# A change to a kernel

A Trainium2 kernel in Tile. Each change is traced through the code before it is run; then its result is given, and at the end why.

## The inputs

From the reference program:

~~~python
D_MODEL = 1024
BATCH = 1
SEQ = 512
DEPTH = 1
SSD_INNER = D_MODEL
SSD_HEAD_DIM = 64
SSD_HEADS = SSD_INNER // SSD_HEAD_DIM
SSD_GROUPS = 4
SSD_STATE = 128
SSD_CHUNK = 128
SSD_CONV = 4
SSD_BC = SSD_GROUPS * SSD_STATE
SSD_CONV_CH = SSD_INNER + 2 * SSD_BC
DT_MIN = 0.001
DT_MAX = 0.1
ATT_HEAD_DIM = 64
ATT_HEADS = D_MODEL // 128
ATT_INNER = ATT_HEADS * ATT_HEAD_DIM
Q_BLOCK = 128
N_GROUPS = 4
EXPERTS_PER_GROUP = 4
N_EXPERTS = N_GROUPS * EXPERTS_PER_GROUP
TOP_K = 2
EXPERT_FF = D_MODEL // 2
IN_SIZES = (SSD_INNER, SSD_CONV_CH, SSD_HEADS, ATT_INNER, ATT_INNER, ATT_INNER, ATT_HEADS, D_MODEL, D_MODEL)
N_IN = sum(IN_SIZES)
N_MOD = 6
DEEPNORM_ALPHA = (2 * DEPTH) ** 0.25
DEEPNORM_BETA = (8 * DEPTH) ** -0.25
LN_EPS = 1e-5
kernel_name = 'hybrid_ssd_fox_hmoe_deepnorm_adaln'
~~~

The reference program's inputs, by name, type and shape:

~~~text
x: float32 [1, 512, 1024]
c: float32 [1, 1024]
w_mod: float32 [1, 1024, 6144]
b_mod: float32 [1, 6144]
w_in: float32 [1, 1024, 6680]
conv_w: float32 [1, 4, 2048]
conv_b: float32 [1, 2048]
dt_bias: float32 [1, 16]
a_log: float32 [1, 16]
d_skip: float32 [1, 16]
ssd_norm_w: float32 [1, 1024]
forget_b: float32 [1, 8]
w_ssd_o: float32 [1, 1024, 1024]
w_att_o: float32 [1, 512, 1024]
w_o: float32 [1, 1024, 1024]
ln1_g: float32 [1, 1024]
ln1_b: float32 [1, 1024]
w_router_group: float32 [1, 1024, 4]
b_router_group: float32 [1, 4]
w_router_expert: float32 [1, 1024, 16]
b_router_expert: float32 [1, 16]
w_gate: float32 [1, 16, 1024, 512]
w_up: float32 [1, 16, 1024, 512]
w_down: float32 [1, 16, 512, 1024]
ln2_g: float32 [1, 1024]
ln2_b: float32 [1, 1024]
~~~

## The kernel

This version passes the check below. Parts that the changes do not touch are left out, as marked.

~~~python
from contextlib import ExitStack, contextmanager
import concourse.bass as bass
import concourse.tile as tile
from concourse import mybir
from concourse.bass import ds
from concourse.masks import make_identity
from concourse._compat import with_exitstack
F32 = mybir.dt.float32
F32R = mybir.dt.float32r
BF16 = mybir.dt.bfloat16
I32 = mybir.dt.int32
AF = mybir.ActivationFunctionType
ALU = mybir.AluOpType
AX = mybir.AxisListType
P = 128
S = 512
D = 1024
NT = S // P
KT = D // P
FF = 512
NE = 16
ALPHA = 2.0 ** 0.25
EPS = 1e-5
NEG = -1.0e30
BIG = 32768.0
UNIT = 512
EVAC = 400
DUE = 8, 4, 4
H = P // 2
INL = 3
MAXO = 10
class Chunk:
    def __init__(self, mem, tl, u0, n):
        self.mem, self.tl, self.u0, self.n = mem, tl, u0, n
        self.ap = mem.tiles[tl][:, u0 * UNIT:(u0 + n) * UNIT]
    def v(self, *dims):
        n = 1
        for d in dims:
            n *= d
        a = self.ap[:, :n]
        if len(dims) == 1:
            return a
        if len(dims) == 2:
            return a.rearrange("p (a b) -> p a b", b=dims[1])
        return a.rearrange("p (a b c) -> p a b c", b=dims[1], c=dims[2])
    def free(self):
        self.mem.free(self)
class Mem:
    def __init__(self, pool, name, n_units, dtype, per_tile=4, tags=()):
        self.tiles, self.state, self.clock, self.name, self.kept, self.packed = [], [], 0, name, 0, False
        while n_units > 0:
            n = min(per_tile, n_units)
            kw = dict(tag=tags[len(self.tiles)], bufs=1) if len(self.tiles) < len(tags) else {}
            self.tiles.append(pool.tile([P, n * UNIT], dtype, name=f"{name}{len(self.tiles)}", **kw))
            self.state.append([0] * n)
            n_units -= n
    def room(self, n, reserve=0):
        if sum(x is not None for st in self.state for x in st) < n + reserve:
            return False
        return any(None not in st[u:u + n] for st in self.state for u in range(0, len(st) - n + 1, n))
    def alloc(self, n):
        best = None
        for t, st in enumerate(self.state):
            for u in range(0, len(st) - n + 1, n):
                run = st[u:u + n]
                if None in run:
                    continue
                key = (n < 4 and t < self.kept, self.packed and None not in st, max(run), t, u)
                if best is None or key < best:
                    best = key
        if best is None:
            raise RuntimeError(f"{self.name}: no room for {n} units: {self.state}")
        t, u = best[-2:]
        for i in range(u, u + n):
            self.state[t][i] = None
        return Chunk(self, t, u, n)
    def free(self, ch):
        self.clock += 1
        for i in range(ch.u0, ch.u0 + ch.n):
            assert self.state[ch.tl][i] is None
            self.state[ch.tl][i] = self.clock
class Banks:
    def __init__(self, tiles):
        self.tiles, self.i = tiles, 0
    def get(self):
        self.i += 1
        return self.tiles[(self.i - 1) % len(self.tiles)]
@with_exitstack
def hybrid_layer(ctx: ExitStack, tc: tile.TileContext, A, out):
    nc = tc.nc
    cp = ctx.enter_context(tc.tile_pool(name="cp", bufs=1))
    psp = ctx.enter_context(tc.tile_pool(name="psp", bufs=1, space=bass.MemoryType.PSUM))
    banks = [psp.tile([P, 512], F32, name=f"bank{i}") for i in range(8)]
# ... lines 94 to 96 left out
    FM = Mem(cp, "fm", 52, F32)
    RM = Mem(cp, "rm", 48, F32R, tags=[f"both{n}" for n in range(12)])
# ... lines 99 to 104 left out
    def row_bcast(src, n, off=0):
        return bass.AP(tensor=src.tensor, offset=src.offset + off, ap=[[0, P], [1, n]])
# ... lines 107 to 121 left out
    def load_wdf():
        nc.sync.dma_start(wdf[:, :, 0:16], w_in_k[:, :, 3072:3088])
        nc.sync.dma_start(wdf[:, :, 16:24], w_in_k[:, :, 4624:4632])
    w_mod_k = w_mod.rearrange("(k p) n -> p k n", p=P)
    def mod_load(c0):
        raw = FM.alloc(4)
        nc.sync.dma_start(raw.v(KT, 256), w_mod_k[:, :, c0:c0 + 256])
        return raw
    def mod_pair(j, kh):
        raw = FM.alloc(4)
        for t, c0 in enumerate((D, 0)):
            nc.sync.dma_start(raw.v(4, 512)[:, :, t * 256:(t + 1) * 256],
                              w_mod_k[:, 4 * kh:4 * kh + 4, c0 + j * 256:c0 + (j + 1) * 256])
        return raw
    mod0 = [mod_pair(0, kh) for kh in range(2)]
    ident = cp.tile([P, P], F32, name="ident")
    make_identity(nc, ident)
    itf = cp.tile([P, P], F32, name="itf")
    nc.gpsimd.iota(itf, pattern=[[1, P]], base=0, channel_multiplier=0, allow_small_or_imprecise_dtypes=True)
    pcol = cp.tile([P, 1], F32, name="pcol")
    nc.gpsimd.iota(pcol, pattern=[[1, 1]], base=0, channel_multiplier=1, allow_small_or_imprecise_dtypes=True)
    tri = cp.tile([P, P], F32, name="tri")
    nc.vector.tensor_scalar(tri, itf, pcol, None, op0=ALU.is_ge)
    negm = cp.tile([P, P], F32, name="negm")
    nc.vector.tensor_scalar(negm, itf, pcol, NEG, op0=ALU.is_gt, op1=ALU.mult)
    ones = cp.tile([P, P], F32, name="ones")
    nc.vector.memset(ones, 1.0)
    epsc = cp.tile([P, 1], F32, name="epsc")
    nc.vector.memset(epsc, EPS)
    bias24 = cp.tile([P, 24], F32, name="bias24")
    nc.gpsimd.dma_start(bias24[:, 0:16], row_bcast(A["dt_bias"], 16))
    nc.gpsimd.dma_start(bias24[:, 16:24], row_bcast(A["forget_b"], 8))
    nega = cp.tile([P, 16], F32, name="nega")
    nc.gpsimd.dma_start(nega, row_bcast(A["a_log"], 16))
    dsr = cp.tile([P, 16], F32, name="dsr")
    nc.gpsimd.dma_start(dsr, row_bcast(A["d_skip"], 16))
    dsk = cp.tile([P, 8], F32, name="dsk")
# ... lines 159 to 161 left out
    cols = cp.tile([P, 112], F32, name="cols")
    colp = tr.get()
    nc.tensor.transpose(colp[:, 0:8], rc, ident[0:8, 0:8])
    nc.vector.tensor_copy(cols[:, 0:8], colp[:, 0:8])
    ctan = cp.tile([P, KT], F32, name="ctan")
    nc.scalar.activation(ctan, cols[:, 0:8], AF.Tanh, scale=0.5)
    cact = cp.tile([P, KT], F32, name="cact")
    nc.vector.scalar_tensor_tensor(cact, ctan, 1.0, cols[:, 0:8], op0=ALU.add, op1=ALU.mult)
    nc.vector.tensor_scalar(cact, cact, 0.5, None, op0=ALU.mult)
    colp = tr.get()
    nc.tensor.transpose(colp[:, 0:104], rw, ident[0:104, 0:104])
    nc.vector.tensor_copy(cols[:, 8:24], colp[:, 0:16])
    nc.vector.tensor_scalar(cols[:, 24:112], colp[:, 16:104], 0.5, None, op0=ALU.mult)
    rwc.free()
    def ln_stats(src, name):
        st = cp.tile([P, 2, 6], F32, name=f"st_{name}")
        mv = cp.tile([P, 4], F32, name=f"mv_{name}")
        for hf in range(2):
            nc.vector.bn_stats(st[:, hf, :], src[:, hf * 512:(hf + 1) * 512])
        nc.vector.bn_aggr(mv[:, 0:2], st)
        nc.scalar.activation(mv[:, 2:3], mv[:, 1:2], AF.Sqrt, bias=epsc)
        nc.vector.reciprocal(mv[:, 2:3], mv[:, 2:3])
        return mv
# ... lines 185 to 189 left out
    def split(hi, lo, src):
        ins = nc.scalar.copy(hi, src)
        nc.vector.tensor_tensor(lo, src, hi.bitcast(F32), op=ALU.subtract)
        return ins
    class Stream:
        def __init__(self):
            self.raws, self.parts, self.raw_of = [], [], {}
            self.nload = self.nsplit = self.ntake = 0
            self.load_ahead, self.split_ahead = 3, 2
        def add(self, units, loads, parts):
            for n, part in enumerate(parts):
                self.parts.append((len(self.raws), n == len(parts) - 1) + part)
            self.raws.append((units, loads))
        def load(self, upto, must):
            while self.nload < len(self.raws) and self.nload <= upto:
                units, loads = self.raws[self.nload]
                if self.nload > must and not FM.room(units):
                    return
                raw = FM.alloc(units)
                loads(raw)
                self.raw_of[self.nload] = raw
                self.nload += 1
        def pump(self):
            pos = self.ntake
            while True:
                if self.nsplit < len(self.parts):
                    at = self.parts[self.nsplit][0]
                    self.load(at + self.load_ahead, at if self.nsplit <= pos else -1)
                if self.nsplit >= len(self.parts) or self.nsplit > pos + self.split_ahead:
                    return
                r, last, units, view, shape = self.parts[self.nsplit]
                if r >= self.nload or (self.nsplit > pos and not RM.room(2 * units)):
                    return
                hi = RM.alloc(units)
                if self.nsplit > pos and not RM.room(units):
                    hi.free()
                    return
                lo = RM.alloc(units)
                hv, lv = hi.v(*shape), lo.v(*shape)
                with tc.issue_after(normed.ins):
                    split(hv, lv, view(self.raw_of[r]))
                if last:
# ... lines 232 to 234 left out
        def take(self):
            self.pump()
            self.ntake += 1
            r = self.parts[self.ntake - 1][1:]
            self.parts[self.ntake - 1] = (self.parts[self.ntake - 1][0],)
            return r
# ... lines 241 to 244 left out
        def loads(raw):
            r = raw.v(k_tiles, n * P)
            j = 0
            while j < n:
                m = 1
                while j + m < n and offs[j + m] == offs[j] + m * P:
                    m += 1
                ws.issued = nc.sync.dma_start(r[:, :, j * P:(j + m) * P], wk[:, :, offs[j]:offs[j] + m * P])
                j += m
        def view(j):
            return lambda raw: raw.v(k_tiles, n * P)[:, :, j * P:(j + 1) * P]
        u = k_tiles * P // UNIT
        ws.add(u * n, loads, [(u, view(j), (k_tiles, P)) for j in range(n)])
    def rows_of(w, k0, nk):
        return w.rearrange("(k p) n -> p k n", p=P)[:, k0:k0 + nk, :]
    def add_rows(w, k0, nk, n):
        def loads(raw):
            nc.sync.dma_start(raw.v(nk, n), rows_of(w, k0, nk))
        def view(t):
            return lambda raw: raw.v(2, D)[:, t, :]
        ws.add(4, loads, [(2, view(t), (D,)) for t in range(2)])
# ... lines 266 to 282 left out
    class Experts:
        def __init__(self, experts, raws):
            self.src = []
            for wg_, wu_, wd_ in experts:
                self.src += [(rows_of(w, k0, 4), 4, FF) for k0 in (0, 4) for w in (wg_, wu_)]
                self.src += [(rows_of(wd_, k0, 2), 2, D) for k0 in (0, 2)]
            self.raws, self.nload, self.ndrop = raws, 0, 0
        def load(self):
            while self.nload < len(self.src) and self.nload < self.ndrop + len(self.raws):
                src, nk, n = self.src[self.nload]
                nc.sync.dma_start(self.piece(self.nload).rearrange("p (a b) -> p a b", b=n), src)
                self.nload += 1
        def piece(self, n):
            return self.raws[n % len(self.raws)]
        def up(self, e, k):
            assert self.nload >= 6 * e + 4
            return [self.piece(6 * e + 2 * (k // 4) + n)[:, k % 4 * FF:(k % 4 + 1) * FF] for n in range(2)]
        def down(self, e, k):
            assert self.nload >= 6 * e + 6
            return [self.piece(6 * e + 4 + k // 2)[:, k % 2 * D + n * 512:k % 2 * D + (n + 1) * 512]
                    for n in range(2)]
        def drop(self, n):
            self.ndrop += n
            self.load()
    ew = Experts([(wg_all[e], wu_all[e], wd_all[e]) for e in range(NE)], [])
    modc = cp.tile([P, 16], F32, name="modc")
    def mod_sum(raws, accs):
        for k in range(KT):
            for raw, acc in zip(raws, accs):
                r = raw.v(KT, 256)[:, k, :]
                if k == 0:
                    nc.vector.tensor_scalar(acc, r, cact[:, 0:1], None, op0=ALU.mult)
                else:
                    nc.vector.scalar_tensor_tensor(acc, r, cact[:, k:k + 1], acc, op0=ALU.mult, op1=ALU.add)
        for raw in raws:
            raw.free()
    def mm3(pt, whi, wlo, act, nk, ks=None):
        for k in ks if ks is not None else range(nk):
            ah, al = act[k]
            nc.tensor.matmul(pt, whi[:, k, :], ah.ap, start=(k == 0), stop=False)
            nc.tensor.matmul(pt, whi[:, k, :], al.ap, start=False, stop=False)
            nc.tensor.matmul(pt, wlo[:, k, :], ah.ap, start=False, stop=(k == nk - 1))
    acc6 = banks[0:3] + banks[5:8]
    hT = []
    for j in range(4):
# ... lines 328 to 338 left out
        for t in range(4):
            nc.tensor.matmul(pt[:, t:t + 1], acc.ap[:, t * P:(t + 1) * P], ones[:, 0:1], start=True, stop=True)
        acc.free()
        for t, sc_ in enumerate((1, 0)):
            o = 8 * sc_ + 2 * j
            nc.vector.scalar_tensor_tensor(modc[:, o:o + 2], pt[:, 2 * t:2 * t + 2], float(sc_),
                                           cols[:, 8 + o:10 + o], op0=ALU.add, op1=ALU.add)
        if j == 3:
            load_wdf()
        ws.load(j, -1)
        for k in (2 * j, 2 * j + 1):
            pt = tr.get()
            for i in range(NT):
                nc.tensor.transpose(pt[:, i * P:(i + 1) * P], xts[i].v(D)[:, k * P:(k + 1) * P], ident)
            hi, lo, full = RM.alloc(1), RM.alloc(1), FM.alloc(1)
            nc.scalar.activation(hi.ap, pt, AF.Identity, bias=modc[:, k:k + 1], scale=modc[:, 8 + k:9 + k])
# ... lines 355 to 368 left out
    def proj(act, nk):
        hi, lo, hv, lv = ws.take()
        pt = mm.get()
        mm3(pt, hv, lv, act, nk)
        hi.free()
        lo.free()
        return pt
    hp = ExitStack()
    hp.enter_context(tc.high_priority(100000))
    wdrc = RM.alloc(1)
    wdr = wdrc.v(KT, 48)
# ... lines 380 to 382 left out
    i2 = cp.tile([48, 24], F32, name="i2")
    nc.vector.tensor_tensor(i2, ident[0:48, 0:24], ident[0:48, 24:48], op=ALU.add)
    pt = tr.get()
    for k in range(KT):
# ... lines 387 to 393 left out
    for c in range(NT):
        nc.tensor.matmul(dfp[:, c, :], dfT.ap[0:48, c * P:(c + 1) * P], i2, start=True, stop=True)
    dfT.free()
    smc, r64c = FM.alloc(2), FM.alloc(1)
    sm = {nm: smc.v(10, NT, 24)[:, n] for n, nm in
          enumerate(("pre", "npre", "u", "s", "s2", "pl", "sp", "a24", "tot", "dtoe"))}
    nc.vector.tensor_tensor(sm["pre"], dfp, bias24[:, None, :].to_broadcast([P, NT, 24]), op=ALU.add)
    nc.vector.tensor_scalar(sm["pre"][:, :, 16:24], sm["pre"][:, :, 16:24], -1.0, None, op0=ALU.mult)
# ... lines 402 to 419 left out
    a24f = sm["a24"].rearrange("p c n -> p (c n)")
    nc.tensor.matmul(pt[:, 0:96], tri, a24f, start=True, stop=True)
    nc.tensor.matmul(pt[:, 96:192], ones, a24f, start=True, stop=True)
    cs = pt[:, 0:96].rearrange("p (c n) -> p c n", n=24)
    nc.vector.tensor_copy(sm["tot"].rearrange("p c n -> p (c n)"), pt[:, 96:192])
    r64 = r64c.v(NT, 24)
    nc.vector.tensor_copy(r64, cs)
    fo = cp.tile([P, 8], F32, name="fo")
# ... lines 428 to 440 left out
    for c in range(NT):
        nc.tensor.transpose(pt[0:24, c * P:(c + 1) * P], r64[:, c, :], ident)
    rowsC = FM.alloc(1)
    nc.scalar.copy(rowsC.ap[0:24], pt[0:24])
    nc.gpsimd.dma_start(rowd, rowsC.ap[0:24])
    rowsC.free()
    def row_of(h):
        r = FM.alloc(1)
        nc.gpsimd.dma_start(r.ap, bass.AP(tensor=rowd.tensor, offset=rowd.offset + h * S, ap=[[0, P], [1, S]]))
        return r
    sums_of = {h: row_of(h) for h in range(2)}
    hp.close()
    def conv(pt, j):
        a = FM.alloc(1)
        t = FM.alloc(1)
        with tc.high_priority(EVAC):
            nc.scalar.copy(t.ap, pt)
            nc.scalar.activation(a.ap, pt, AF.Identity, bias=cols[:, 88 + j:89 + j], scale=cols[:, 72 + j:73 + j])
# ... lines 459 to 472 left out
    def proj_in():
        return ready.pop(0) if ready else proj(hT, KT)
    for g in range(4):
# ... lines 476 to 481 left out
        for t in range(2):
            pt = proj_in()
            th, z = FM.alloc(1), FM.alloc(1)
            with tc.high_priority(EVAC):
                nc.scalar.activation(th.ap, pt, AF.Tanh, scale=0.5)
                nc.scalar.copy(z.ap, pt)
# ... lines 488 to 491 left out
        for c in range(NT):
            nc.tensor.matmul(pt[:, c * P:(c + 1) * P], Bc.ap[:, c * P:(c + 1) * P], Cc.ap[:, c * P:(c + 1) * P],
                             start=True, stop=True)
        cbm = FM.alloc(1)
        nc.vector.tensor_tensor(cbm.v(NT, P), pt.rearrange("p (c l) -> p c l", l=P),
                                tri[:, None, :].to_broadcast([P, NT, P]), op=ALU.mult)
        pt = tr.get()
        for c in range(3):
            nc.tensor.transpose(pt[:, c * P:(c + 1) * P], Bc.ap[:, c * P:(c + 1) * P], ident)
        Bt = FM.alloc(1)
        nc.scalar.copy(Bt.ap[:, 0:384], pt[:, 0:384])
# ... lines 503 to 507 left out
        for c2 in range(2):
            pt = tr.get()
            for c in (2 * c2, 2 * c2 + 1):
                for t in range(2):
                    o = (c % 2) * 256 + t * P
                    nc.tensor.transpose(pt[:, o:o + P], xs[t].ap[:, c * P:(c + 1) * P], ident)
            pv = pt.rearrange("p (c h d) -> p c h d", c=2, h=4)
            hsl = slice(4 * g, 4 * g + 4)
# ... lines 516 to 524 left out
        for c in range(3):
            nc.tensor.matmul(pts[c // 2][:, (c % 2) * 256:(c % 2) * 256 + 256], Bt.ap[:, c * P:(c + 1) * P],
                             xde.v(4, 256)[:, c, :], start=True, stop=True)
        Bt.free()
        xde.free()
# ... lines 530 to 536 left out
        for t in range(2):
            j = 2 * g + t
            Ms = []
            E = FM.alloc(1)
            for h in range(2 * j + 2, 2 * j + 4):
                sums_of[h] = row_of(h)
            for hh in range(2):
                h = 2 * j + hh
                M = sums_of.pop(h)
# ... lines 546 to 554 left out
            for c in range(1, NT):
                nc.tensor.matmul(po[:, c * P:(c + 1) * P], sv[:, c - 1, t * P:(t + 1) * P],
                                 Cc.ap[:, c * P:(c + 1) * P], start=True, stop=True)
            nc.vector.tensor_tensor(E.ap[:, P:], po[:, P:], E.ap[:, P:], op=ALU.mult)
            py = sc.get()
            for c in range(NT):
                for hh in range(2):
                    nc.tensor.matmul(py[hh * 64:(hh + 1) * 64, c * P:(c + 1) * P], xdv[:, c, 2 * t + hh, :],
                                     Ms[hh].ap[:, c * P:(c + 1) * P], start=True, stop=True)
            y = FM.alloc(1)
            nc.vector.scalar_tensor_tensor(y.ap, xs[t].ap, dsk[:, j:j + 1], py, op0=ALU.mult, op1=ALU.add)
# ... lines 566 to 585 left out
    pt = tr.get()
    nc.tensor.matmul(pt, ones, ssq.ap, start=True, stop=True)
    nc.scalar.activation(ssq.ap, pt, AF.Sqrt, bias=epsc, scale=1.0 / (4.0 * D))
    nc.vector.reciprocal(ssq.ap, ssq.ap)
# ... lines 590 to 600 left out
    mm.tiles = banks[0:2]
    heads = [(hh, slice(hh * 64, (hh + 1) * 64)) for hh in range(2)]
    for j in range(4):
# ... lines 604 to 608 left out
        for c in range(NT):
            nc.tensor.transpose(pt[:, c * P:(c + 1) * P], vv.ap[:, c * P:(c + 1) * P], ident)
        vt = FM.alloc(1)
        nc.scalar.copy(vt.ap, pt)
        vv.free()
        po = banks[2]
        mxs = cp.tile([P, 2, NT, 2], F32, name=f"mxs{j}")
# ... lines 616 to 625 left out
        for i in range(NT):
            w = (i + 1) * P
            pss = [sc.get(), sc.get()]
            for (hh, hs), ps in zip(heads, pss):
                nc.tensor.matmul(ps[:, 0:w], q.ap[hs, i * P:(i + 1) * P], kk.ap[hs, 0:w], start=True, stop=True)
            PTs = []
            for (hh, hs), ps in zip(heads, pss):
                L = FM.alloc(1)
# ... lines 634 to 640 left out
                sm_ = mxs[:, hh, i, 1:2]
                nc.vector.tensor_reduce(mx, L.ap[:, 0:w], axis=AX.X, op=ALU.max, negate=True)
                nc.scalar.activation(L.ap[:, 0:w], L.ap[:, 0:w], AF.Exp, bias=mx, accum_out=sm_)
                nc.vector.reciprocal(sm_, sm_)
                nc.vector.tensor_scalar(L.ap[:, 0:w], L.ap[:, 0:w], sm_, None, op0=ALU.mult)
                pp = tr.get()
                for c in range(i + 1):
                    nc.tensor.transpose(pp[:, c * P:(c + 1) * P], L.ap[:, c * P:(c + 1) * P], ident)
                L.free()
                PT = FM.alloc(1)
# ... lines 651 to 668 left out
    mm.tiles = banks[0:3]
    r64c.free()
    br = cp.tile([P, 20], F32, name="br")
    wr = cp.tile([P, KT, 20], F32, name="wr")
    with tc.issue_after(ws.issued.ins):
        nc.sync.dma_start(wr[:, :, 0:4], A["w_router_group"][0].rearrange("(k p) n -> p k n", p=P))
        nc.sync.dma_start(wr[:, :, 4:20], A["w_router_expert"][0].rearrange("(k p) n -> p k n", p=P))
# ... lines 676 to 679 left out
    def mod_row(idx, plus, row, col=None):
        def piece(j):
# ... lines 682 to 687 left out
            pt = tr.get()
            nc.tensor.matmul(pt[:, 0:256], ones, a, start=True, stop=True)
            if col is not None:
                for t in range(2):
                    nc.tensor.matmul(pt[:, 256 + t:257 + t], a[:, t * P:(t + 1) * P], ones[:, 0:1],
                                     start=True, stop=True)
                nc.vector.tensor_scalar(col[:, 2 * j:2 * j + 2], pt[:, 256:258], plus, None, op0=ALU.add)
            nc.vector.tensor_scalar(row[:, j * 256:(j + 1) * 256], pt[:, 0:256], plus, None, op0=ALU.add)
# ... lines 696 to 699 left out
    col2 = cp.tile([P, 2, KT], F32, name="col2")
# ... lines 701 to 704 left out
    def some(due):
        while todo and len(todo) > 16 - due:
            todo.pop(0)()
# ... lines 708 to 754 left out
    def rtile(nm, shape, dt=F32):
        if dt is I32:
            return cp.tile(shape, dt, name=f"rt_{nm}")
        n = 1
        for d in shape[1:]:
            n *= d
        w = n if dt is F32 else -(-n // 2)
        a = rtc[0][:, rtc[1]:rtc[1] + w]
        if dt is not F32:
            a = a.bitcast(dt)[:, 0:n]
        rtc[1] += -(-w // 2) * 2
        for ax_ in range(len(shape) - 1, 1, -1):
            a = a.rearrange("p (a b) -> p a b", b=shape[ax_]) if ax_ == len(shape) - 1 else \
                a.rearrange("p (a b) c -> p a b c", b=shape[ax_])
        return a
# ... lines 770 to 776 left out
    half = rtile("half", [P, 1])
    nc.vector.tensor_scalar(half, pcol, float(H), None, op0=ALU.is_ge)
    nc.vector.tensor_scalar(itb[:, 0:H], itf[:, 0:H], 1.0, None, op0=ALU.add)
    nc.vector.tensor_copy(itb[:, H:P], itb[:, 0:H])
    itbs = [itb] + [rtile(f"itb{t}", [P, P], BF16) for t in range(1, INL)]
    for t in range(1, INL):
        nc.vector.tensor_scalar(itbs[t], itb, float(t * H), None, op0=ALU.add)
    aux = rtile("aux", [P, NT, NE, 5], BF16)
    pcol2 = rtile("pcol2", [P, 1])
    nc.vector.tensor_scalar(pcol2, pcol, 2.0, None, op0=ALU.mult)
    nc.vector.tensor_copy(aux[:, :, :, 0], pcol2.unsqueeze(2).to_broadcast([P, NT, 16]))
    for c in range(NT):
        nc.vector.memset(aux[:, c, :, 1], float(2 * c * P) - BIG)
    bigb = rtile("bigb", [P, 5], BF16)
    nc.vector.memset(bigb, 0.0)
# ... lines 792 to 802 left out
    for _ in range(3):
        ew.raws.append(FM.alloc(4).ap)
    ew.load()
    lgg, lge = rtile("lgg", [P, NT, 4]), rtile("lge", [P, NT, 16])
    gm, m1c, m2c, tmx = (rtile(n, [P, NT]) for n in ("gm", "m1c", "m2c", "tmx"))
# ... lines 808 to 815 left out
        def over(a, m):
            return a[:, sl].unsqueeze(2).to_broadcast([P, n, m])
        def first_max(mx, src, t, m):
            nc.vector.tensor_reduce(mx[:, sl], src, axis=AX.X, op=ALU.max)
            if n == 1:
                nc.vector.scalar_tensor_tensor(t[:, sl], src, mx[:, sl], rev[:, None, 0:m], op0=ALU.is_equal,
                                               op1=ALU.mult)
            else:
                nc.vector.tensor_tensor(t[:, sl], src, over(mx, m), op=ALU.is_equal)
                nc.vector.tensor_tensor(t[:, sl], t[:, sl], rev[:, None, 0:m].to_broadcast([P, n, m]), op=ALU.mult)
            nc.vector.tensor_reduce(tmx[:, sl], t[:, sl], axis=AX.X, op=ALU.max)
# ... lines 827 to 846 left out
    def ranks(sl):
        for i in range(sl.start, sl.stop):
            pr = brk[:, i * 20:(i + 1) * 20]
            for c in range(i):
                nc.tensor.matmul(pr, onesb, selb[:, c, :], start=(c == 0), stop=False)
            nc.tensor.matmul(pr, trisb, selb[:, i, :], start=(i == 0), stop=True)
        pr = brk[:, 20 * sl.start:20 * sl.stop].rearrange("p (c n) -> p c n", n=20)
        nc.vector.scalar_tensor_tensor(rk[:, sl], pr,
                                       1.0, selb[:, sl], op0=ALU.add, op1=ALU.mult)
    @contextmanager
    def in_order(engines):
        traced = nc.cur_bb.bb.instructions
        n, prev = len(traced), {}
        yield
        for ins in traced[n:]:
            if ins.engine in engines:
                if ins.engine in prev:
                    tc.add_manual_dep(ins, prev[ins.engine], mybir.DependencyInfo(
                        mybir.DependencyClass.NoSync, mybir.DependencyReason.DATA), reason="in_order")
                prev[ins.engine] = ins.name
    h2s, h2Ts, wps = [None] * NT, [None] * NT, [None] * NT
    def w_o(i):
        wps[i] = [mm2.get(), mm2.get()]
        tsl = slice(i * P, (i + 1) * P)
        for halves in ((0,), (1,)) if i == NT - 1 else ((0, 1),):
            for k in range(KT):
                mh, ml = mg[k]
                wh, wl = wo[k][0:2]
                for sta, mov in ((mh, wh), (mh, wl), (ml, wh)):
                    for hf in halves:
                        nc.tensor.matmul(wps[i][hf], sta.ap[:, tsl], mov.ap[:, hf * 512:(hf + 1) * 512],
                                         start=(k == 0 and sta is mh and mov is wh),
                                         stop=(k == KT - 1 and sta is ml))
    def norms(i):
        r, mv = xrs[i], cp.tile([P, 8], F32, name=f"mv_{i}")
        h2s[i] = FM.alloc(2)
        h2, junk = h2s[i].v(D), jk.v(D)
        for hf in range(2):
            hs = slice(hf * 512, (hf + 1) * 512)
            nc.vector.tensor_tensor(h2[:, hs], wps[i][hf], gt1[:, hs], op=ALU.mult)
        nc.vector.scalar_tensor_tensor(r, r, ALPHA, h2, op0=ALU.mult, op1=ALU.add, accum_out=mv[:, 0:1])
        for n, (dst, gain, bias, acc) in enumerate(((r, ln1g, ln1b, mv[:, 4:5]), (h2, sc2, sh2, None))):
            m_, v_ = mv[:, 4 * n + 1:4 * n + 2], mv[:, 4 * n + 2:4 * n + 3]
            nc.vector.tensor_scalar(m_, mv[:, 4 * n:4 * n + 1], -1.0 / D, None, op0=ALU.mult)
# ... lines 891 to 893 left out
            nc.vector.reciprocal(v_, v_)
            if acc is not None:
                nc.vector.scalar_tensor_tensor(dst, h2, v_, bias, op0=ALU.mult, op1=ALU.add, accum_out=acc)
            else:
                nc.vector.scalar_tensor_tensor(dst, h2, v_, bias, op0=ALU.mult, op1=ALU.add)
        nc.gpsimd.dma_start(h2d[i * P:(i + 1) * P, :], h2)
    def transposed(i):
        h2Ts[i] = FM.alloc(2)
        h2T, h2 = h2Ts[i].v(D), h2s[i].v(D)
        for hf in range(2):
            pt = tr.get()
            for k in range(4):
                nc.tensor.transpose(pt[:, k * P:(k + 1) * P], h2[:, (4 * hf + k) * P:(4 * hf + k + 1) * P], ident)
            nc.scalar.copy(h2T[:, hf * 512:(hf + 1) * 512], pt)
        h2s[i].free()
    def logits(i):
        h2T = h2Ts[i].v(D)
        for k in range(KT):
            nc.tensor.matmul(blg[:, i * 20:(i + 1) * 20], h2T[:, k * P:(k + 1) * P], wr[:, k, :],
                             start=(k == 0), stop=(k == KT - 1))
        h2Ts[i].free()
    def keep_x1(i):
        r = xrs[i]
        nc.scalar.mul(r, r, ALPHA)
        nc.gpsimd.dma_start(moed[i * P:(i + 1) * P, :], r)
    ET = mybir.EngineType
    i3, h3 = NT - 1, [slice(hf * 512, (hf + 1) * 512) for hf in range(2)]
    st3 = cp.tile([P, 2, 6], F32, name="st3")
    mv3 = cp.tile([P, 4], F32, name="mv3")
    t3, h23 = [], []
    def stat3():
        nc.vector.bn_aggr(mv3[:, 0:2], st3)
        nc.scalar.activation(mv3[:, 2:3], mv3[:, 1:2], AF.Sqrt, bias=epsc)
        nc.vector.reciprocal(mv3[:, 2:3], mv3[:, 2:3])
    def last_sum():
        t, r = t3[0].v(D), xrs[i3]
        for hf, hs in enumerate(h3):
            nc.vector.tensor_tensor(t[:, hs], wps[i3][hf], gt1[:, hs], op=ALU.mult)
            nc.vector.scalar_tensor_tensor(r[:, hs], r[:, hs], ALPHA, t[:, hs], op0=ALU.mult, op1=ALU.add)
            nc.vector.bn_stats(st3[:, hf, :], r[:, hs])
        stat3()
    def last_norms():
        t, r = t3[0].v(D), xrs[i3]
        for hf, hs in enumerate(h3):
            nc.vector.scalar_tensor_tensor(r[:, hs], r[:, hs], mv3[:, 0:1], ln1g[:, hs], op0=ALU.subtract, op1=ALU.mult)
            nc.vector.scalar_tensor_tensor(r[:, hs], r[:, hs], mv3[:, 2:3], ln1b[:, hs], op0=ALU.mult, op1=ALU.add)
            nc.vector.bn_stats(st3[:, hf, :], r[:, hs])
        stat3()
        nc.vector.scalar_tensor_tensor(mv3[:, 3:4], mv3[:, 0:1], -1.0, mv3[:, 2:3], op0=ALU.mult, op1=ALU.mult)
        for hf, hs in enumerate(h3):
            nc.scalar.activation(t[:, hs], r[:, hs], AF.Identity, bias=mv3[:, 3:4], scale=mv3[:, 2:3])
    def last_h2():
        h23.append(FM.alloc(2))
        h2, h2T = h23[0].v(D), h2Ts[i3].v(D)
        for hf, hs in enumerate(h3):
            pt = tr.get()
            for k in range(4 * hf, 4 * hf + 4):
                nc.tensor.transpose(pt[:, k % 4 * P:(k % 4 + 1) * P], h2T[:, k * P:(k + 1) * P], ident)
            nc.scalar.copy(h2[:, hs], pt)
            nc.scalar.dma_start(h2d[i3 * P:(i3 + 1) * P, hs], h2[:, hs])
    def last_logits():
        t = t3[0].v(D)
        h2Ts[i3] = FM.alloc(2)
        h2T = h2Ts[i3].v(D)
        for hf in range(2):
            pt = tr.get()
            for k in range(4 * hf, 4 * hf + 4):
                nc.tensor.transpose(pt[:, k % 4 * P:(k % 4 + 1) * P], t[:, k * P:(k + 1) * P], ident)
            for k in range(4 * hf, 4 * hf + 4):
                nc.scalar.activation(h2T[:, k * P:(k + 1) * P], pt[:, k % 4 * P:(k % 4 + 1) * P], AF.Identity,
                                     bias=col2[:, 1, k:k + 1], scale=col2[:, 0, k:k + 1])
        for k in range(KT):
            nc.tensor.matmul(blg3[:, 0:20], h2T[:, k * P:(k + 1) * P], wr[:, k, :], start=(k == 0), stop=(k == KT - 1))
    bgu, bys, bhid, bix = (banks[0], banks[1], banks[1]), [banks[2], banks[6]], banks[5], banks[7]
    h2d2 = h2d.rearrange("s (h d) -> (s h) d", h=2)
    moed2 = moed.rearrange("s (h d) -> (s h) d", h=2)
    xgs, xTs, sgs, yos, ohs = {}, {}, [], [], []
    hidT = []
    kinds = (0, 0), (0, 1), (1, 0), (1, 1), (0, 2)
    def clear_early(BM):
        for et in kinds:
            xgs[et] = BM.alloc(1).ap
        sgs.extend(BM.alloc(1).ap for _ in range(2))
        for a in (*xgs.values(), *sgs):
            nc.gpsimd.memset(a, 0.0)
    def setup_experts():
        for c_ in (gt1c, sc2c, sh2c):
            c_.free()
        FM.packed = True
        for et in kinds:
            xTs[et] = FM.alloc(1).ap
        xgs[1, 2], xTs[1, 2] = xgs[0, 2], xTs[0, 2]
        yos.extend(FM.alloc(1).ap for _ in range(2))
        hidT.append(FM.alloc(1).v(4, H))
# ... lines 988 to 990 left out
        while FM.room(4):
            ew.raws.append(FM.alloc(4).ap)
        ew.raws.append(xrc[1].ap)
        ew.load()
    ixs = [[rtile(f"ix{e}{t}", [P, 1], I32) for t in range(INL)] for e in range(3)]
    gws = [[rtile(f"gw{e}{t}", [P, 1]) for t in range(INL)] for e in range(3)]
    ixl = [rtile(f"ixl{e}", [P, 1], I32) for e in range(2)]
    gwl = [rtile(f"gwl{e}", [P, 1]) for e in range(2)]
    rkx = rtile("rkx", [P, NT])
    def onehots(oh, ranks, slots):
        for c in range(NT):
            nc.vector.tensor_scalar(oh[:, c, :], slots, ranks[:, c:c + 1], None, op0=ALU.is_equal)
    def tokens(oh, au, ix, gw, xg, n0=0, n1=5, at=128):
        pi = bix[:, at + n0:at + n1]
        nc.tensor.matmul(pi, onesb, bigb[:, n0:n1], start=True, stop=False)
        for c in range(NT):
            nc.tensor.matmul(pi, oh[:, c, :], au(c)[:, n0:n1], start=False, stop=(c == NT - 1))
        if n0 == 0:
            nc.vector.tensor_scalar(ix, bix[:, at:at + 1], bix[:, at + 1:at + 2], half, op0=ALU.add, op1=ALU.add)
            nc.gpsimd.indirect_dma_start(out=xg, out_offset=None, in_=h2d2,
                                         in_offset=bass.IndirectOffsetOnAxis(ap=ix[:, 0:1], axis=0),
                                         bounds_check=2 * S - 1, oob_is_err=False)
        if n1 == 5:
            nc.vector.tensor_reduce(gw, bix[:, at + 2:at + 5], axis=AX.X, op=ALU.add)
    def oh_of(e, t):
        return ohs[t if e or t == 2 else 3 + t]
    def tile_ranks(e, t):
        onehots(oh_of(e, t), rk[:, :, e], itbs[t])
    def tile_tokens(e, t, n0=0, n1=5):
        tokens(oh_of(e, t), lambda c: aux[:, c, e, :], ixs[e % 3][t], gws[e % 3][t], xgs[e % 2, t], n0, n1,
               128 + 8 * (e % 2 * 3 + t))
    def x_columns(xg, xT):
        pt = tr.get()
        for b in range(4):
            nc.tensor.transpose(pt[:, b * P:(b + 1) * P], xg[:, b * P:(b + 1) * P], ident)
        nc.scalar.copy(xT, pt)
    def gates_of_all():
        ge = rtile("ge", [P, NT, 4])
        nc.vector.tensor_tensor(ge, lgg, gm.unsqueeze(2).to_broadcast([P, NT, 4]), op=ALU.subtract)
        nc.scalar.activation(ge, ge, AF.Exp)
        gp, ew, p1, p2 = (rtile(n, [P, NT]) for n in ("gp", "ew", "p1", "p2"))
        nc.vector.tensor_tensor(ew, m2c, m1c, op=ALU.subtract)
        nc.scalar.activation(ew, ew, AF.Exp)
        nc.vector.tensor_tensor(oh2, selb[:, :, 0:16], oh1, op=ALU.subtract)
        nc.vector.tensor_reduce(gp, ge, axis=AX.X, op=ALU.add)
        nc.vector.scalar_tensor_tensor(p1, ew, 1.0, gp, op0=ALU.add, op1=ALU.mult)
        nc.vector.reciprocal(p1, p1)
        nc.vector.tensor_tensor(p2, p1, ew, op=ALU.mult)
        nc.vector.tensor_tensor(oh1, oh1, p1.unsqueeze(2).to_broadcast([P, NT, 16]), op=ALU.mult)
        nc.vector.tensor_tensor(oh2, oh2, p2.unsqueeze(2).to_broadcast([P, NT, 16]), op=ALU.mult)
        gates = rtile("gates", [P, NT, 16])
        nc.vector.tensor_tensor(gates, oh1, oh2, op=ALU.add)
        for t in range(3):
            nc.vector.tensor_copy(aux[:, :, :, 2 + t], gates)
            if t < 2:
                nc.vector.tensor_tensor(gates, gates, aux[:, :, :, 2 + t], op=ALU.subtract)
    NB = S // H - INL
    cnt = rtile("cnt", [P, 16])
    cnti = rtile("cnti", [P, 17], I32)
    ext = rtile("ext", [P, NB, 16])
    nov = rtile("nov", [P, 1])
    pc = banks[1][:, 0:20]
    def counts(c0, c1):
        for c in range(c0, c1):
            nc.tensor.matmul(pc, onesb, selb[:, c, :], start=(c == 0), stop=(c == NT - 1))
    def over_counts():
        nc.vector.tensor_copy(cnt, pc[:, 0:16])
        nc.vector.tensor_copy(cnti[:, 0:16], cnt)
        for b in range(NB):
            nc.vector.tensor_scalar(ext[:, b, :], cnt, float((b + INL) * H) + 0.5, None, op0=ALU.is_gt)
        nc.vector.tensor_reduce(nov, ext, axis=AX.XY, op=ALU.add)
        nc.vector.tensor_copy(cnti[:, 16:17], nov)
    jk = FM.alloc(2)
    t3.append(FM.alloc(2))
    first3, last1 = slice(0, NT - 1), slice(NT - 1, NT)
    with in_order((ET.PE, ET.DVE, ET.Activation)):
        for i in range(NT):
            w_o(i)
            if i in (1, 2):
                norms(i - 1)
                keep_x1(i - 1)
        norms(2)
        keep_x1(2)
        for hi, lo in mg:
            hi.free()
            lo.free()
        for t in wo:
            t[0].free()
            t[1].free()
        for st_ in RM.state:
            st_[:] = [None] * 4
        BM = Mem(cp, "bm", 48, F32, tags=[f"both{n}" for n in range(12)])
        BM.packed = True
        clear_early(BM)
        while BM.room(4):
            ew.raws.append(BM.alloc(4).ap)
        ew.raws.append(xrc[0].ap)
        ew.load()
        jk.free()
        transposed(0)
        transposed(1)
        last_sum()
        logits(0)
        transposed(2)
        logits(1)
        logits(2)
        last_norms()
        ew.raws.append(ln1c.ap)
        ew.load()
        route(first3)
        last_logits()
        keep_x1(i3)
        ranks(first3)
        counts(0, NT - 1)
        last_h2()
        for c_ in (t3[0], h23[0], h2Ts[i3]):
            c_.free()
        setup_experts()
        route(last1)
        ranks(last1)
        counts(NT - 1, NT)
        early = [(e, t) for e in range(2) for t in range(2)]
        for e, t in early:
            tile_ranks(e, t)
            tile_tokens(e, t, 0, 2)
        over_counts()
        for t in range(2):
            x_columns(xgs[0, t], xTs[0, t])
        gates_of_all()
        nc.vector.tensor_copy(gt2[H:P, 0:512], gt2[H:P, 512:1024])
    gt2h = gt2[:, 0:512]
    def up(strm, e, xT, bank):
        for k in range(KT):
            for n, w in enumerate(strm.up(e, k)):
                nc.tensor.matmul(bank[n * H:(n + 1) * H], xT[:, (2 * (k % 4) + k // 4) * H:(2 * (k % 4) + k // 4 + 1) * H],
                                 w, start=(k == 0), stop=(k == KT - 1))
    def hidden(bank, sg):
        nc.scalar.activation(sg[H:P], bank[0:H], AF.Silu)
        nc.vector.tensor_tensor(sg[H:P], sg[H:P], bank[H:P], op=ALU.mult)
    def hidden_columns(sg):
        for t in range(4):
            nc.tensor.transpose(bhid[:, t * P:(t + 1) * P], sg[:, t * P:(t + 1) * P], ident)
        nc.vector.tensor_copy(hidT[0], bhid.rearrange("p (k s) -> p k s", s=P)[:, :, H:P])
    def down(strm, e, bank):
        for k in range(4):
            for n, w in enumerate(strm.down(e, k)):
                nc.tensor.matmul(bank[n * H:(n + 1) * H], hidT[0][:, k, :], w, start=(k == 0), stop=(k == 3))
    def add(bank, yo, ix, gw):
        nc.vector.scalar_tensor_tensor(yo, bank, gw, gt2h, op0=ALU.mult, op1=ALU.mult)
        nc.gpsimd.indirect_dma_start(out=moed2, in_=yo, in_offset=None, compute_op=ALU.add,
                                     out_offset=bass.IndirectOffsetOnAxis(ap=ix[:, 0:1], axis=0),
                                     bounds_check=2 * S - 1, oob_is_err=False)
    def body(e, t):
        bank, by, yo, sg = bgu[t], bys[t % 2], yos[t % 2], sgs[t % 2]
        with in_order((ET.PE, ET.DVE, ET.Activation)):
            if t == 0:
                if e + 2 < NE:
                    for u in range(2):
                        tile_ranks(e + 2, u)
                tile_ranks(e, 2)
            if t == 1:
                tile_tokens(e, 2)
            up(ew, e, xTs[e % 2, t], bank)
            if e == 0 and t == 0:
                for e_, t_ in early:
                    tile_tokens(e_, t_, 2, 5)
            hidden(bank, sg)
            nc.vector.tensor_copy(ixl[e % 2], ixs[e % 3][t])
            nc.vector.tensor_copy(gwl[e % 2], gws[e % 3][t])
            if t:
                down(ew, e, by)
                add(by, yo, ixs[e % 3][t - 1], gws[e % 3][t - 1])
            elif e:
                down(ew, e - 1, by)
                add(by, yo, ixl[1 - e % 2], gwl[1 - e % 2])
                ew.drop(2)
            if t == 0 and e + 1 < NE:
                for u in range(2):
                    x_columns(xgs[1 - e % 2, u], xTs[1 - e % 2, u])
            if t == 1:
                x_columns(xgs[e % 2, 2], xTs[e % 2, 2])
            hidden_columns(sg)
            if t == 0 and e + 2 < NE:
                for u in range(2):
                    tile_tokens(e + 2, u)
    n_toks = [nc.values_load(cnti[0:1, e:e + 1], min_val=0, max_val=S) for e in range(NE)]
    n_over = nc.values_load(cnti[0:1, 16:17], min_val=0, max_val=MAXO)
    n_raw = len(ew.raws)
    assert n_raw >= 18
    for e in range(NE):
        body(e, 0)
        with tc.If(n_toks[e] > H):
            body(e, 1)
            with tc.If(n_toks[e] > 2 * H):
                body(e, 2)
        if e + 1 < NE:
            ew.drop(4)
    down(ew, NE - 1, bys[0])
    add(bys[0], yos[0], ixl[(NE - 1) % 2], gwl[(NE - 1) % 2])
    spare = [ew.piece(6 * (NE - 3) + n) for n in range(18)]
    ms, gs = ([spare[6 + 2 * a + i // 2][:, i % 2 * D:(i % 2 + 1) * D] for i in range(NT)] for a in range(2))
    ln2g, ln2b = spare[10][:, 0:D], spare[11][:, 0:D]
    nc.sync.dma_start(ln2g, row_bcast(A["ln2_g"], D))
    nc.sync.dma_start(ln2b, row_bcast(A["ln2_b"], D))
    rtc[:] = spare[10][:, D:2 * D], 0
    cum, own, start_ = (rtile(n, [P, 16]) for n in ("cum", "own", "start"))
    done, ohe = (rtile(n, [P, MAXO, 16]) for n in ("done", "ohe"))
    oe, ob = (rtile(n, [P, MAXO]) for n in ("oe", "ob"))
    oei = rtile("oei", [P, MAXO], I32)
    rkt = rtile("rkt", [P, NT, 16])
    auxt = rtile("auxt", [P, NT, 5, 16])
    auxf = rtile("auxf", [P, NT, 5])
    auxc = rtile("auxc", [P, NT, 5], BF16)
    def over_tables():
        nc.vector.tensor_reduce(own, ext.rearrange("p b e -> p e b"), axis=AX.X, op=ALU.add)
        nc.vector.tensor_copy(cum, own)
        for e in range(1, 16):
            nc.vector.tensor_tensor(cum[:, e:e + 1], cum[:, e:e + 1], cum[:, e - 1:e], op=ALU.add)
        nc.vector.tensor_tensor(start_, cum, own, op=ALU.subtract)
        nc.vector.tensor_tensor(done, cum[:, None, :].to_broadcast([P, MAXO, 16]),
                                itf[:, 0:MAXO].unsqueeze(2).to_broadcast([P, MAXO, 16]), op=ALU.is_le)
        nc.vector.tensor_reduce(oe, done, axis=AX.X, op=ALU.add)
        nc.vector.tensor_tensor(ohe, itf[:, None, 0:16].to_broadcast([P, MAXO, 16]),
                                oe.unsqueeze(2).to_broadcast([P, MAXO, 16]), op=ALU.is_equal)
        nc.vector.tensor_tensor(done, ohe, start_[:, None, :].to_broadcast([P, MAXO, 16]), op=ALU.mult)
        nc.vector.tensor_reduce(ob, done, axis=AX.X, op=ALU.add)
        nc.vector.tensor_tensor(ob, itf[:, 0:MAXO], ob, op=ALU.subtract)
        nc.vector.tensor_scalar(ob, ob, float(H), float(INL * H), op0=ALU.mult, op1=ALU.add)
        nc.vector.tensor_scalar(oe, oe, 15.0, None, op0=ALU.min)
        nc.vector.tensor_copy(oei, oe)
    def over(t):
        if t == 0:
            over_tables()
        e_reg = nc.sync.value_load(oei[0:1, t:t + 1], min_val=0, max_val=NE - 1)
        strm = Experts([[w[ds(e_reg, 1)].rearrange("e k n -> (e k) n") for w in (wg_all, wu_all, wd_all)]], spare[0:6])
        strm.load()
        nc.vector.tensor_tensor(rkt, rk[:, :, 0:16], ohe[:, t:t + 1, :].to_broadcast([P, NT, 16]), op=ALU.mult)
        nc.vector.tensor_reduce(rkx, rkt, axis=AX.X, op=ALU.add)
# ... lines 1229 to 1235 left out
        tokens(ohs[0], lambda c: auxc[:, c, :], ixs[0][0], gws[0][0], xgs[0, 0])
        x_columns(xgs[0, 0], xTs[0, 0])
        up(strm, 0, xTs[0, 0], bgu[0])
        hidden(bgu[0], sgs[0])
        hidden_columns(sgs[0])
        down(strm, 0, bys[1])
        add(bys[1], yos[1], ixs[0][0], gws[0][0])
    with ExitStack() as nest:
        for t in range(MAXO):
            nest.enter_context(tc.If(n_over > t))
            over(t)
    for i in range(NT):
        nc.sync.dma_start(ms[i], moed[i * P:(i + 1) * P, :])
    mvs = [cp.tile([P, 4], F32, name=f"mv_y{i}") for i in range(NT)]
    with in_order((ET.DVE, ET.Activation)):
        nc.scalar.activation(mvs[0][:, 3:4], epsc, AF.Sqrt)
        for i in range(NT):
            st = cp.tile([P, 2, 6], F32, name=f"st_y{i}")
            mv = mvs[i]
            for hf in range(2):
                nc.vector.bn_stats(st[:, hf, :], ms[i][:, hf * 512:(hf + 1) * 512])
            nc.vector.bn_aggr(mv[:, 0:2], st)
            nc.scalar.activation(mv[:, 2:3], mv[:, 1:2], AF.Sqrt, bias=epsc)
# ... lines 1259 to 1262 left out
_INS = ['x', 'c', 'w_mod', 'b_mod', 'w_in', 'conv_w', 'conv_b', 'dt_bias', 'a_log', 'd_skip', 'ssd_norm_w',
        'forget_b', 'w_ssd_o', 'w_att_o', 'w_o', 'ln1_g', 'ln1_b', 'w_router_group', 'b_router_group',
        'w_router_expert', 'b_router_expert', 'w_gate', 'w_up', 'w_down', 'ln2_g', 'ln2_b']
def kernel(**inputs):
    import numpy as _np
    import concourse.bacc as _bacc
    import concourse.tile as _tile
    from concourse import mybir as _mybir
    from concourse.bass_utils import run_bass_kernel_spmd as _run
    nc = _bacc.Bacc("TRN2", target_bir_lowering=False, num_devices=1)
    arrays, args = {}, {}
    for name in _INS:
        a = _np.ascontiguousarray(inputs[name])
        arrays[f"in_{name}"] = a
        args[name] = nc.dram_tensor(f"in_{name}", a.shape, _mybir.dt.from_np(a.dtype), kind="ExternalInput").ap()
    out = nc.dram_tensor("out_0", (1, S, D), F32, kind="ExternalOutput").ap()
    with _tile.TileContext(nc) as tc:
        hybrid_layer(tc, args, out)
    r = _run(nc, [arrays], core_ids=[0])
    return r.results[0]["out_0"]
~~~

## The check

Each version is built for the chip and then run in the instruction-level simulator with its race detector on. The run must end, and the outputs must be finite and agree with the reference within bounds. A version can fail by a data race, a semaphore race, a deadlock, NaN or inf, wrong values, a read of memory that it has not written, or a refusal by the build. The simulator fills memory that was never written with NaN and refuses most reads of bytes that still belong to an earlier tile. Tile gives a tile its slot at its first write; tiles of one tag take their slots in the order in which the code first writes them, while other ready work may be reordered; a deadlock over slots is found when the kernel is built.

## Change 1, to the kernel above

~~~diff
--- before.py
+++ after.py
@@ -26,7 +26,7 @@
 UNIT = 512
 EVAC = 400
 DUE = 8, 4, 4
-H = P // 2
+H, Q = P // 2, P // 4
 INL = 3
 MAXO = 10
 class Chunk:
@@ -1047,6 +1047,7 @@
     NB = S // H - INL
     cnt = rtile("cnt", [P, 16])
     cnti = rtile("cnti", [P, 17], I32)
+    fewi = rtile("fewi", [P, INL * 16], I32)
     ext = rtile("ext", [P, NB, 16])
     nov = rtile("nov", [P, 1])
     pc = banks[1][:, 0:20]
@@ -1060,6 +1061,8 @@
             nc.vector.tensor_scalar(ext[:, b, :], cnt, float((b + INL) * H) + 0.5, None, op0=ALU.is_gt)
         nc.vector.tensor_reduce(nov, ext, axis=AX.XY, op=ALU.add)
         nc.vector.tensor_copy(cnti[:, 16:17], nov)
+        for t in range(INL):
+            nc.vector.tensor_scalar(fewi[:, t * 16:(t + 1) * 16], cnt, float(t * H + Q) + 0.5, None, op0=ALU.is_lt)
     jk = FM.alloc(2)
     t3.append(FM.alloc(2))
     first3, last1 = slice(0, NT - 1), slice(NT - 1, NT)
@@ -1124,12 +1127,28 @@
             for n, w in enumerate(strm.up(e, k)):
                 nc.tensor.matmul(bank[n * H:(n + 1) * H], xT[:, (2 * (k % 4) + k // 4) * H:(2 * (k % 4) + k // 4 + 1) * H],
                                  w, start=(k == 0), stop=(k == KT - 1))
+    def up_few(strm, e, xT, bank):
+        for k in range(KT):
+            at = (2 * (k % 4) + k // 4) * H
+            for n, w in enumerate(strm.up(e, k)):
+                for hf in range(2):
+                    o = n * H + hf * Q
+                    nc.tensor.matmul(bank[o:o + Q, 0:256], xT[:, at:at + Q], w[:, hf * 256:(hf + 1) * 256],
+                                     start=(k == 0), stop=(k == KT - 1), tile_position=(0, o))
     def hidden(bank, sg):
         nc.scalar.activation(sg[H:P], bank[0:H], AF.Silu)
         nc.vector.tensor_tensor(sg[H:P], sg[H:P], bank[H:P], op=ALU.mult)
-    def hidden_columns(sg):
-        for t in range(4):
-            nc.tensor.transpose(bhid[:, t * P:(t + 1) * P], sg[:, t * P:(t + 1) * P], ident)
+    def hidden_columns(sg, is_few=None):
+        with ExitStack() as arms:
+            if is_few is not None:
+                with tc.If(is_few > 0) as few:
+                    for t in range(4):
+                        o = H + t // 2 * Q
+                        nc.tensor.transpose(bhid[:, t * P + H:t * P + H + Q], sg[o:o + Q, t % 2 * P:(t % 2 + 1) * P],
+                                            ident[o:o + Q, o:o + Q])
+                arms.enter_context(few.Else())
+            for t in range(4):
+                nc.tensor.transpose(bhid[:, t * P:(t + 1) * P], sg[:, t * P:(t + 1) * P], ident)
         nc.vector.tensor_copy(hidT[0], bhid.rearrange("p (k s) -> p k s", s=P)[:, :, H:P])
     def down(strm, e, bank):
         for k in range(4):
@@ -1142,7 +1161,8 @@
                                      bounds_check=2 * S - 1, oob_is_err=False)
     def body(e, t):
         bank, by, yo, sg = bgu[t], bys[t % 2], yos[t % 2], sgs[t % 2]
-        with in_order((ET.PE, ET.DVE, ET.Activation)):
+        engines = ET.PE, ET.DVE, ET.Activation
+        with in_order(engines):
             if t == 0:
                 if e + 2 < NE:
                     for u in range(2):
@@ -1150,7 +1170,11 @@
                 tile_ranks(e, 2)
             if t == 1:
                 tile_tokens(e, 2)
+        with tc.If(few_of[t][e] > 0) as few:
+            up_few(ew, e, xTs[e % 2, t], bank)
+        with few.Else():
             up(ew, e, xTs[e % 2, t], bank)
+        with in_order(engines):
             if e == 0 and t == 0:
                 for e_, t_ in early:
                     tile_tokens(e_, t_, 2, 5)
@@ -1169,12 +1193,15 @@
                     x_columns(xgs[1 - e % 2, u], xTs[1 - e % 2, u])
             if t == 1:
                 x_columns(xgs[e % 2, 2], xTs[e % 2, 2])
-            hidden_columns(sg)
+        hidden_columns(sg, few_of[t][e])
+        with in_order(engines):
             if t == 0 and e + 2 < NE:
                 for u in range(2):
                     tile_tokens(e + 2, u)
     n_toks = [nc.values_load(cnti[0:1, e:e + 1], min_val=0, max_val=S) for e in range(NE)]
     n_over = nc.values_load(cnti[0:1, 16:17], min_val=0, max_val=MAXO)
+    few_of = [[nc.values_load(fewi[0:1, t * 16 + e:t * 16 + e + 1], engines=(ET.PE,), min_val=0, max_val=1)
+               for e in range(NE)] for t in range(INL)]
     n_raw = len(ew.raws)
     assert n_raw >= 18
     for e in range(NE):
~~~

### Trace

1. The hunks, in order.
- Hunk 1 adds `Q = P // 4` = 32.
- Hunk 2 adds the I32 tile `fewi` [128, 48] from `cp`.
- Hunk 3 makes `over_counts` write `fewi` from `cnt` with `is_lt`.
- Hunk 4 adds `up_few` (32-partition matmuls with `tile_position` into `bgu[t]`, columns 0:256) and gives `hidden_columns` an If/Else, with four 32×128 transposes into `bhid` = `banks[5]`.
- Hunk 5 names `engines`.
- Hunk 6 puts `up_few`/`up` under If/Else, outside `in_order`.
- Hunk 7 moves `hidden_columns` out of `in_order` and adds 48 `values_load` of `fewi` on PE only.

2. `fewi`. It takes 192 bytes per partition; growth is small. It is written in `over_counts()`, after `cnt` and before the loads. The thresholds are 32.5, 96.5 and 160.5, so tile t is "few" when its own share, cnt − 64t, is at most 32. With 512 tokens × 2 over 16 experts the mean count is 64. An expert with 65 to 96 tokens runs `body(e, 1)` in the few arm, and one with at most 32 runs `body(e, 0)` there. The few arm will run for some experts on any plausible routing.

3. Are the arms PE-only, as `engines=(ET.PE,)` requires? `up_few`, `up`, and both transpose loops hold only `nc.tensor` instructions. The `tensor_copy` into `hidT[0]` stands after the `ExitStack` closes. The condition is needed on PE alone.

4. Registers. The 48 new loads join 17 existing ones on PE, all issued before the expert loop, making 65 values. Is that over the limit? The Trainium skill does not say how many registers a sequencer holds. This stays an open risk of build refusal, not a finding.

5. `up_few` by hand. For k = 0, `at` = 0; k = 3 gives 384; k = 4 gives 64; k = 7 gives 448, ending at 480 within 512. The offsets o are 0, 32, 64, 96 for (n, hf) = (0,0), (0,1), (1,0), (1,1). lhsT is [128, 32], rhs [128, 256], output [32, 256] starting at partition o, which equals the column in `tile_position=(0, o)`. Do the four `start=(k == 0)` matmuls clear each other's bits? The Trainium skill (PSUM — Partial Sum Buffer) states that the cleared region is the bank times the quadrants written, and groups in different quadrants are independent. Each group has its own quadrant and all share row tile 0, so the sums hold.

6. `hidden` after `up_few`. It reads `bank[0:H]` and `bank[H:P]` over all 512 columns, while `up_few` wrote 0:256. Who wrote 256:512? `banks[0]` and `banks[1]` served in `mm.tiles` for full 512-column projections under the same tile, so the bytes are written and old. Silu and the product of old finite values land in `sg[64:128, 256:512]`. In columns 0:256, `sg[64:96]` holds silu(gate) × up for features 0:256, and `sg[96:128]` for features 256:512. The few transposes read `t % 2 * P` up to 256, so the stale half is never consumed.

7. The few transposes by hand.
- t = 0: o = 64, in `sg[64:96, 0:128]`, out `bhid[:, 64:96]`.
- t = 1: o = 64, in `sg[64:96, 128:256]`, out `bhid[:, 192:224]`.
- t = 2: o = 96, in `sg[96:128, 0:128]`, out `bhid[:, 320:352]`.
- t = 3: o = 96, in `sg[96:128, 128:256]`, out `bhid[:, 448:480]`.
The features are 0:128, 128:256, 256:384, 384:512 in turn, matching `hidT[0][:, k, :]`, and `ident[o:o + Q, o:o + Q]` is a 32×32 identity starting at the same partition as the data. The arithmetic is right.

8. Slots 32 to 63 in the few arm. The copy takes columns 64:128 of each block, so 96:128 are old contents of `banks[5]`, which is listed in `acc6`; its use there lies in lines left out. They pass through `down` into `yo` rows 32:64 and 96:128. For those slots the one-hot is zero, so `gw` sums only the `bigb` seed. The lines that finish `bigb` (792 to 802) are left out; the `- BIG` in `aux` points to an index beyond `bounds_check=2 * S - 1`, which drops the row. Old finite values do no harm on the printed lines.

9. Neighbours on PE in step 7. Transposes t = 0, 1 contract over partitions 64:96, t = 2, 3 over 96:128. The Trainium skill (TensorE: Matmul & The Clock Gate) states that the row tile follows the operands' start partition, and that K = 32 matmuls in distinct row groups run concurrently, starting about 4 ns apart. So t = 1 is row tile 64 and t = 2 is row tile 96. Both write all 128 partitions of `banks[5]`, hence the same bank and the same four quadrants. Does anything separate them? The columns are disjoint (192:224 against 320:352), so no data dependency joins them. Tile gives two TensorE instructions on one tile queue order only. No other instruction lies between t = 1 and t = 2 in the arm, and no semaphore wait. The Trainium skill (PSUM — Partial Sum Buffer) states that different row tiles may not access one bank at the same time, that software must synchronise them, and that such writes raise the collision error at four or more fp32 columns. Here each writes 32. The attention code, with `q.ap[hs]` at partitions 0 and 64, takes two banks, `pss = [sc.get(), sc.get()]`; the new loop takes one. This is a PSUM bank conflict between t = 1 and t = 2.

10. Could the build stop earlier on o = 96? The transposes pass no `tile_position`, and 96 is among the legal positions 0/32/64/96. Whether the builder derives it unaided is not decided by the printed lines.

11. The split `in_order` blocks. `nc.cur_bb` is read afresh at each entry, and no If opens inside one. The ordering edges lost are NoSync only; If blocks are scheduled as units, and the read of `bhid` by DVE depends on both arms through the tile. `up` and `x_columns` keep their data edges on `xTs`.

12. Weighing. Values, accumulation bits and stale reads close in steps 5 to 8. Two build risks remain unproven: PE register pressure from 65 loaded values, and operands at partition 96. The one fault that the printed lines establish is the pair of unsynchronised row-tile writes into `banks[5]` in the few arm, met at the first expert tile with at most 32 tokens. The forecast is a PSUM bank conflict reported by the race detector, with a build refusal as the second possibility.

Verdict before the run: it fails with a data race (chance of passing: 20 in 100).

### Result

The version failed with a data race.

~~~text
PsumBankConflict: PSUM bank conflict (core 0): PE WRITE(bank5_66) and the earlier PE WRITE(bank5_66) both use PSUM bank 5, partitions 0-31, and nothing orders them: the earlier instruction is PE instruction #2432 and engine PE is only synchronized with PE instructions through #2425. PSUM collision: two Tensor Engine matmuls from different row tiles (stationary operands at SBUF partitions 64 and 96, tiling mode 32x128) write the same PSUM bank quadrant (partitions 0-127 and 0-127) without ordering. The PE array runs different row tiles of one tiling mode concurrently; on trn2 this is NRT error 1004 (PSUM_COLLISION) at 4 or more fp32 columns per matmul and silently wrong sums at 1-2 columns.
Prior Instruction I-4864 :  PE Matmult out=[dt.float32@bank5_66_set+192:[[512, 128], [1, 32]]] in=[dt.float32@ident_112_set+8256:[[128, 32], [1, 32]], dt.float32@bm1_3753_set+131712:[[2048, 32], [1, 128]]] start_tensor_calc=True stop_tensor_calc=True is_transpose=True tile_size=(32, 128) tile_position=(64, 0) 
Current Instruction I-4865 :  PE Matmult out=[dt.float32@bank5_66_set+320:[[512, 128], [1, 32]]] in=[dt.float32@ident_112_set+12384:[[128, 32], [1, 32]], dt.float32@bm1_3753_set+197120:[[2048, 32], [1, 128]]] start_tensor_calc=True stop_tensor_calc=True is_transpose=True tile_size=(32, 128) tile_position=(96, 0) 
~~~

## Trying a fix

Step 9 found this fault: I-4864 and I-4865, tile_position (64, 0) and (96, 0), are its transposes t = 1 and t = 2 into bank5, columns 192 and 320. Selecting the rows with ident columns over all 128 partitions leaves one row tile.

~~~diff
--- before.py
+++ after.py
@@ -1145,6 +1145,6 @@
                     for t in range(4):
                         o = H + t // 2 * Q
-                        nc.tensor.transpose(bhid[:, t * P + H:t * P + H + Q], sg[o:o + Q, t % 2 * P:(t % 2 + 1) * P],
-                                            ident[o:o + Q, o:o + Q])
+                        nc.tensor.matmul(bhid[:, t * P + H:t * P + H + Q], sg[:, t % 2 * P:(t % 2 + 1) * P],
+                                         ident[:, o:o + Q], start=True, stop=True)
                 arms.enter_context(few.Else())
             for t in range(4):
~~~

Each matmul contracts over 128 partitions, so no row tiles differ. Its output is sg rows o to o + 31 transposed, in the same columns as before. The other rows meet zeros of ident and are finite: rows 0:64 are cleared, rows 64:128 written by hidden. The new risk is a real fp32 matmul in place of a transpose. Later few arms, stale slots 32 to 63 and other hidden faults remain possible, but passing looks likely. Chance of passing: 82 in 100.

The patched version passed the check.

The run confirms that the 48 loads build, that the values agree and that the race detector accepts the few arm; the patched version was not run on a chip. The patch cures the fault: all four instructions sit at row position 0. It gives up the 32-row contraction and any overlap of row tiles, but keeps the If, the 32-column outputs and `up_few`. No other printed place needs the same mend.

## Why change 1 failed

Tile gives two TensorE instructions on one PSUM tile queue order only, which is not enough across row tiles. The rule stands in the message and in the Trainium skill (PSUM — Partial Sum Buffer), which agree: different row tiles must not write one bank × quadrant at once, and at 4 or more fp32 columns the chip raises error 1004. By that rule a run on the chip would end in the same error; no such run is shown. Before the change, the full 128-partition transposes kept every write of this loop at row position 0.

The trace in hindsight. Step 9 decided it and holds. The doubts of steps 4 and 10 are settled: the kernel built with the 65 loaded values, and the message shows `tile_position=(96, 0)` derived for a transpose that passed none. Step 6 took the stale columns of `banks[0]` and `banks[1]` as finite, and step 8 rested on left-out lines for `bigb` and `acc6`; the patched version keeps both reads, and the check accepted them. No second fault showed.

To carry over. When a change slices matmul or transpose operands to fewer than 128 partitions, list each instruction's operand start partition, output bank and output quadrants. Instructions in different row tiles of one tiling mode that write the same bank and quadrant, with nothing but queue order between them, need separate banks, a wait or an explicit drain, or a common row position, even when their columns are disjoint.
